# Causal masking of the SSD intra-chunk decay matrix, moved ahead of the exponential for prompt chunks and sample tokens

A Trainium2 kernel in Tile, reviewed for correctness before it was run.

## The reference

~~~python
import jax, jax.numpy as jnp
from jax import lax
import numpy as np
D_MODEL = 1024
BATCH = 1
SEQ = 512
DEPTH = 1
DEC_BATCH = 8
DEC_SEQ = 4
PAST_LEN = 4096
PAGE_SIZE = 128
SSD_EXPAND = 2
D_SSD = SSD_EXPAND * D_MODEL
SSD_HEADDIM = 64
SSD_HEADS = D_SSD // SSD_HEADDIM
SSD_GROUPS = 4
SSD_HPG = SSD_HEADS // SSD_GROUPS
D_STATE = 128
SSD_CONV = 4
SSD_CHUNK = 128
D_XBC = D_SSD + 2 * SSD_GROUPS * D_STATE
D_LRU = D_MODEL
LRU_BLOCKS = 8
LRU_BW = D_LRU // LRU_BLOCKS
LRU_CONV = 4
LRU_C = 8.0
D_FF = 3 * D_MODEL
FFN_CONV = 3
ALPHA = (2.0 * DEPTH) ** 0.25
BETA = (8.0 * DEPTH) ** -0.25
LN_EPS = 1e-5
RMS_EPS = 1e-6
D_IN = D_SSD + D_XBC + SSD_HEADS + 2 * D_LRU + 2 * D_MODEL
kernel_name = "hybrid_ssd_rglru_convffn_step"
def layer_norm(x, g, b):
    xf = x.astype(jnp.float32)
    mu = jnp.mean(xf, -1, keepdims=True)
    var = jnp.mean(jnp.square(xf - mu), -1, keepdims=True)
    return ((xf - mu) * lax.rsqrt(var + LN_EPS) * g + b).astype(x.dtype)
def rms_norm(x, g, dtype):
    xf = x.astype(jnp.float32)
    return (xf * lax.rsqrt(jnp.mean(jnp.square(xf), -1, keepdims=True) + RMS_EPS) * g).astype(dtype)
def causal_dwconv(u, buf, w, b):
    K = w.shape[0]
    L = u.shape[1]
    xp = jnp.concatenate([buf.astype(u.dtype), u], axis=1)
    y = b + sum(w[k] * xp[:, k:k + L] for k in range(K))
    return y, xp[:, L:]
def ssd_scan(x, dt, A, Bm, Cm, h0):
    f32 = jnp.float32
    b, L = x.shape[:2]
    Q = SSD_CHUNK if L % SSD_CHUNK == 0 else L
    nc = L // Q
    G, Hg, P, N = SSD_GROUPS, SSD_HPG, SSD_HEADDIM, D_STATE
    x = x.astype(f32).reshape(b, nc, Q, G, Hg, P)
    dt = dt.astype(f32).reshape(b, nc, Q, G, Hg)
    Bm = Bm.astype(f32).reshape(b, nc, Q, G, N)
    Cm = Cm.astype(f32).reshape(b, nc, Q, G, N)
    dA = dt * A.astype(f32).reshape(G, Hg)
    a_cs = jnp.cumsum(dA, axis=2)
    xdt = x * dt[..., None]
    seg = a_cs[:, :, :, None] - a_cs[:, :, None, :]
    causal = jnp.tril(jnp.ones((Q, Q), bool))[:, :, None, None]
    decay = jnp.exp(jnp.where(causal, seg, -jnp.inf))
    cb = jnp.einsum('bclgn,bcsgn->bclsg', Cm, Bm)
    y_diag = jnp.einsum('bclsg,bclsgh,bcsghp->bclghp', cb, decay, xdt)
    decay_to_end = jnp.exp(a_cs[:, :, -1:] - a_cs)
    states = jnp.einsum('bclgn,bclgh,bclghp->bcghpn', Bm, decay_to_end, xdt)
    chunk_decay = jnp.exp(a_cs[:, :, -1])
    def step(h, inp):
        s, d = inp
        return d[..., None, None] * h + s, h
    h_init = h0.astype(f32).reshape(b, G, Hg, P, N)
    h_last, h_prev = lax.scan(step, h_init,
                              (jnp.moveaxis(states, 1, 0), jnp.moveaxis(chunk_decay, 1, 0)))
    h_prev = jnp.moveaxis(h_prev, 0, 1)
    y_off = jnp.einsum('bclgn,bcghpn,bclgh->bclghp', Cm, h_prev, jnp.exp(a_cs))
    y = (y_diag + y_off).reshape(b, L, SSD_HEADS, P)
    return y, h_last.reshape(b, SSD_HEADS, P, N)
def ssd_branch(z, xbc, dt_raw, conv_buf, h0, conv_w, conv_b, dt_bias, a_log, d_skip, norm_g):
    xbc, new_buf = causal_dwconv(xbc, conv_buf, conv_w, conv_b)
    xbc = jax.nn.silu(xbc)
    b, L = xbc.shape[:2]
    GN = SSD_GROUPS * D_STATE
    xs = xbc[..., :D_SSD].reshape(b, L, SSD_HEADS, SSD_HEADDIM)
    Bm = xbc[..., D_SSD:D_SSD + GN].reshape(b, L, SSD_GROUPS, D_STATE)
    Cm = xbc[..., D_SSD + GN:].reshape(b, L, SSD_GROUPS, D_STATE)
    dt = jax.nn.softplus(dt_raw.astype(jnp.float32) + dt_bias)
    A = -jnp.exp(a_log.astype(jnp.float32))
    y, h_last = ssd_scan(xs, dt, A, Bm, Cm, h0)
    y = y + d_skip[:, None] * xs
    y = y.reshape(b, L, D_SSD) * jax.nn.silu(z)
    return rms_norm(y, norm_g, z.dtype), h_last.astype(h0.dtype), new_buf
def rglru_branch(xr, gy, conv_buf, h0, start_pos, conv_w, conv_b, wa, ba, wx, bx, lam):
    f32 = jnp.float32
    xr, new_buf = causal_dwconv(xr, conv_buf, conv_w, conv_b)
    b, L = xr.shape[:2]
    xb = xr.reshape(b, L, LRU_BLOCKS, LRU_BW)
    r = jax.nn.sigmoid(jnp.einsum('blnc,ncd->blnd', xb, wa) + ba).reshape(b, L, D_LRU).astype(f32)
    i = jax.nn.sigmoid(jnp.einsum('blnc,ncd->blnd', xb, wx) + bx).reshape(b, L, D_LRU).astype(f32)
    log_a = -LRU_C * r * jax.nn.softplus(-lam.astype(f32))
    a = jnp.exp(log_a)
    mult = jnp.sqrt(1.0 - jnp.exp(2.0 * log_a))
    first = (start_pos + jnp.arange(L)) == 0
    mult = jnp.where(first[None, :, None], 1.0, mult)
    u = mult * i * xr.astype(f32)
    u = u.at[:, 0].add(a[:, 0] * h0.astype(f32))
    def combine(c1, c2):
        a1, b1 = c1
        a2, b2 = c2
        return a1 * a2, a2 * b1 + b2
    _, h = lax.associative_scan(combine, (a, u), axis=1)
    y = h * jax.nn.gelu(gy.astype(f32))
    return y.astype(xr.dtype), h[:, -1].astype(h0.dtype), new_buf
def conv_ffn(x, buf, w_gate, w_up, conv_w, conv_b, w_down):
    g, new_buf = causal_dwconv(x @ w_gate, buf, conv_w, conv_b)
    h = jax.nn.gelu(g) * (x @ w_up)
    return h @ w_down, new_buf
def block(x, start_pos, ssd_h, ssd_buf, lru_h, lru_buf, ffn_buf, p):
    proj = x @ p['w_in']
    sizes = (D_SSD, D_XBC, SSD_HEADS, D_LRU, D_LRU, D_MODEL, D_MODEL)
    cuts = tuple(int(c) for c in np.cumsum(sizes)[:-1])
    z, xbc, dt_raw, lru_x, lru_y, g_ssd, g_lru = jnp.split(proj, cuts, axis=-1)
    y_ssd, ssd_h_new, ssd_buf_new = ssd_branch(
        z, xbc, dt_raw, ssd_buf, ssd_h, p['ssd_conv_w'], p['ssd_conv_b'], p['ssd_dt_bias'],
        p['ssd_a_log'], p['ssd_d'], p['ssd_norm_g'])
    y_lru, lru_h_new, lru_buf_new = rglru_branch(
        lru_x, lru_y, lru_buf, lru_h, start_pos, p['lru_conv_w'], p['lru_conv_b'],
        p['lru_wa'], p['lru_ba'], p['lru_wx'], p['lru_bx'], p['lru_lambda'])
    gate_ssd = jax.nn.sigmoid(g_ssd + p['b_gate'][:D_MODEL])
    gate_lru = jax.nn.sigmoid(g_lru + p['b_gate'][D_MODEL:])
    merged = gate_ssd * (y_ssd @ p['w_ssd_out']) + gate_lru * (y_lru @ p['w_lru_out'])
    x1 = layer_norm(ALPHA * x + merged @ p['w_o'], p['ln1_g'], p['ln1_b'])
    f, ffn_buf_new = conv_ffn(x1, ffn_buf, p['ffn_w_gate'], p['ffn_w_up'],
                              p['ffn_conv_w'], p['ffn_conv_b'], p['ffn_w_down'])
    y = layer_norm(ALPHA * x1 + f, p['ln2_g'], p['ln2_b'])
    return y, (ssd_h_new, ssd_buf_new, lru_h_new, lru_buf_new, ffn_buf_new)
def trunk(x, start_pos, ssd_h, ssd_buf, lru_h, lru_buf, ffn_buf, w):
    outs = [[] for _ in range(5)]
    for l in range(DEPTH):
        p = {k: v[l] for k, v in w.items()}
        x, new = block(x, start_pos, ssd_h[l], ssd_buf[l], lru_h[l], lru_buf[l], ffn_buf[l], p)
        for o, s in zip(outs, new):
            o.append(s)
    return x, tuple(jnp.stack(o) for o in outs)
def setup_inputs(seed: int = 0) -> dict:
    key = jax.random.key(seed)
    ks = iter(jax.random.split(key, 40))
    nrm = lambda shape, s: jax.random.normal(next(ks), shape, jnp.float32) * s
    unif = lambda shape, lo, hi: jax.random.uniform(next(ks), shape, jnp.float32, lo, hi)
    Dp = DEPTH
    dt0 = jnp.exp(unif((Dp, SSD_HEADS), np.log(1e-3), np.log(1e-1)))
    a0 = unif((Dp, D_LRU), 0.9, 0.999)
    return {
        'x_prompt': nrm((BATCH, SEQ, D_MODEL), 1.0),
        'x_sample': nrm((DEC_BATCH, DEC_SEQ, D_MODEL), 1.0),
        'state_ssd': nrm((Dp, DEC_BATCH, SSD_HEADS, SSD_HEADDIM, D_STATE), 0.1),
        'cache_ssd_conv': nrm((Dp, DEC_BATCH, SSD_CONV - 1, D_XBC), 1.0),
        'state_lru': nrm((Dp, DEC_BATCH, D_LRU), 0.5),
        'cache_lru_conv': nrm((Dp, DEC_BATCH, LRU_CONV - 1, D_LRU), 1.0),
        'cache_ffn_conv': nrm((Dp, DEC_BATCH, FFN_CONV - 1, D_FF), 1.0),
        'w_in': nrm((Dp, D_MODEL, D_IN), D_MODEL ** -0.5),
        'b_gate': nrm((Dp, 2 * D_MODEL), 0.01),
        'ssd_conv_w': nrm((Dp, SSD_CONV, D_XBC), SSD_CONV ** -0.5),
        'ssd_conv_b': nrm((Dp, D_XBC), 0.01),
        'ssd_dt_bias': dt0 + jnp.log(-jnp.expm1(-dt0)),
        'ssd_a_log': jnp.log(unif((Dp, SSD_HEADS), 1.0, 16.0)),
        'ssd_d': 1.0 + nrm((Dp, SSD_HEADS), 0.01),
        'ssd_norm_g': 1.0 + nrm((Dp, D_SSD), 0.01),
        'w_ssd_out': nrm((Dp, D_SSD, D_MODEL), BETA * D_SSD ** -0.5),
        'lru_conv_w': nrm((Dp, LRU_CONV, D_LRU), LRU_CONV ** -0.5),
        'lru_conv_b': nrm((Dp, D_LRU), 0.01),
        'lru_wa': nrm((Dp, LRU_BLOCKS, LRU_BW, LRU_BW), LRU_BW ** -0.5),
        'lru_ba': nrm((Dp, LRU_BLOCKS, LRU_BW), 0.01),
        'lru_wx': nrm((Dp, LRU_BLOCKS, LRU_BW, LRU_BW), LRU_BW ** -0.5),
        'lru_bx': nrm((Dp, LRU_BLOCKS, LRU_BW), 0.01),
        'lru_lambda': jnp.log(a0) - jnp.log1p(-a0),
        'w_lru_out': nrm((Dp, D_LRU, D_MODEL), BETA * D_LRU ** -0.5),
        'w_o': nrm((Dp, D_MODEL, D_MODEL), BETA * D_MODEL ** -0.5),
        'ln1_g': 1.0 + nrm((Dp, D_MODEL), 0.01),
        'ln1_b': nrm((Dp, D_MODEL), 0.01),
        'ffn_w_gate': nrm((Dp, D_MODEL, D_FF), D_MODEL ** -0.5),
        'ffn_w_up': nrm((Dp, D_MODEL, D_FF), BETA * D_MODEL ** -0.5),
        'ffn_conv_w': nrm((Dp, FFN_CONV, D_FF), FFN_CONV ** -0.5),
        'ffn_conv_b': nrm((Dp, D_FF), 0.01),
        'ffn_w_down': nrm((Dp, D_FF, D_MODEL), BETA * D_FF ** -0.5),
        'ln2_g': 1.0 + nrm((Dp, D_MODEL), 0.01),
        'ln2_b': nrm((Dp, D_MODEL), 0.01),
    }
def reference(x_prompt, x_sample, state_ssd, cache_ssd_conv, state_lru, cache_lru_conv,
              cache_ffn_conv, w_in, b_gate, ssd_conv_w, ssd_conv_b, ssd_dt_bias, ssd_a_log,
              ssd_d, ssd_norm_g, w_ssd_out, lru_conv_w, lru_conv_b, lru_wa, lru_ba, lru_wx,
              lru_bx, lru_lambda, w_lru_out, w_o, ln1_g, ln1_b, ffn_w_gate, ffn_w_up,
              ffn_conv_w, ffn_conv_b, ffn_w_down, ln2_g, ln2_b):
    w = dict(w_in=w_in, b_gate=b_gate, ssd_conv_w=ssd_conv_w, ssd_conv_b=ssd_conv_b,
             ssd_dt_bias=ssd_dt_bias, ssd_a_log=ssd_a_log, ssd_d=ssd_d, ssd_norm_g=ssd_norm_g,
             w_ssd_out=w_ssd_out, lru_conv_w=lru_conv_w, lru_conv_b=lru_conv_b, lru_wa=lru_wa,
             lru_ba=lru_ba, lru_wx=lru_wx, lru_bx=lru_bx, lru_lambda=lru_lambda,
             w_lru_out=w_lru_out, w_o=w_o, ln1_g=ln1_g, ln1_b=ln1_b, ffn_w_gate=ffn_w_gate,
             ffn_w_up=ffn_w_up, ffn_conv_w=ffn_conv_w, ffn_conv_b=ffn_conv_b,
             ffn_w_down=ffn_w_down, ln2_g=ln2_g, ln2_b=ln2_b)
    bp = x_prompt.shape[0]
    z_ssd = jnp.zeros((DEPTH, bp) + state_ssd.shape[2:], state_ssd.dtype)
    z_ssd_buf = jnp.zeros((DEPTH, bp) + cache_ssd_conv.shape[2:], cache_ssd_conv.dtype)
    z_lru = jnp.zeros((DEPTH, bp) + state_lru.shape[2:], state_lru.dtype)
    z_lru_buf = jnp.zeros((DEPTH, bp) + cache_lru_conv.shape[2:], cache_lru_conv.dtype)
    z_ffn_buf = jnp.zeros((DEPTH, bp) + cache_ffn_conv.shape[2:], cache_ffn_conv.dtype)
    y_prompt, (p_ssd, p_ssd_buf, p_lru, p_lru_buf, p_ffn_buf) = trunk(
        x_prompt, 0, z_ssd, z_ssd_buf, z_lru, z_lru_buf, z_ffn_buf, w)
    y_sample, (s_ssd, s_ssd_buf, s_lru, s_lru_buf, s_ffn_buf) = trunk(
        x_sample, PAST_LEN, state_ssd, cache_ssd_conv, state_lru, cache_lru_conv,
        cache_ffn_conv, w)
    return (y_prompt, y_sample, p_ssd, p_ssd_buf, p_lru, p_lru_buf, p_ffn_buf,
            s_ssd, s_ssd_buf, s_lru, s_lru_buf, s_ffn_buf)
_first_inputs = setup_inputs
def setup_inputs(seed=0):
    import zlib
    import numpy as np
    out = dict(_first_inputs(seed))
    spreads = {}
    factors = {'b_gate': 8.0,
     'ssd_conv_b': 3.382,
     'ssd_d': 8.0,
     'ssd_norm_g': 8.0,
     'lru_ba': 8.0,
     'lru_bx': 8.0,
     'ln1_g': 5.505,
     'ln1_b': 5.475,
     'ffn_conv_b': 8.0,
     'ln2_g': 5.456,
     'ln2_b': 5.68}
    for name, (base, spread) in spreads.items():
        noise = np.random.default_rng([zlib.crc32(name.encode()), seed]).standard_normal(out[name].shape)
        drawn = base * np.exp(spread * noise) if base else spread * noise
        out[name] = __import__('jax').numpy.asarray(drawn.astype(out[name].dtype))
    for name, factor in factors.items():
        out[name] = (out[name] * factor).astype(out[name].dtype)
    return out
_narrow_inputs = setup_inputs
def setup_inputs(seed=0):
    out = dict(_narrow_inputs(seed))
    wider = {'ssd_d': 7.59,
     'ssd_norm_g': 6.2,
     'lru_ba': 3.39,
     'ln1_g': 5.01,
     'ln1_b': 4.98,
     'ffn_conv_b': 5.19,
     'ln2_g': 6.17,
     'ln2_b': 6.14}
    for name, times in wider.items():
        mean = out[name].mean()
        out[name] = (mean + times * (out[name] - mean)).astype(out[name].dtype)
    return out
_drawn_inputs = setup_inputs
def setup_inputs(seed=0):
    import zlib
    import numpy as np
    out = dict(_drawn_inputs(seed))
    spreads = {}
    factors = {}
    for name, (base, spread) in spreads.items():
        noise = np.random.default_rng([zlib.crc32(name.encode()), seed]).standard_normal(out[name].shape)
        drawn = base * np.exp(spread * noise) if base else spread * noise
        out[name] = __import__('jax').numpy.asarray(drawn.astype(out[name].dtype))
    for name, factor in factors.items():
        out[name] = (out[name] * factor).astype(out[name].dtype)
    return out
~~~

## The kernel before

This version produced NaN or inf:

~~~text
NonfiniteError: dt.float32@ps_361_2178_set:[[512, 128], [1, 128]]_acted has 1912 nonfinite elements, 11.669921875%
~~~

Parts that the change does not touch are left out, as marked.

~~~python
from collections import deque
from contextlib import ExitStack
import numpy as np
import concourse.bass as bass
import concourse.tile as tile
from concourse import mybir
from concourse._compat import with_exitstack
F32 = mybir.dt.float32
F32R = mybir.dt.float32r
AF = mybir.ActivationFunctionType
ALU = mybir.AluOpType
P = 128
D = 1024
SEQ = 512
NB = 8
NS = 4
TOT = SEQ + NB * NS
HALVES = ((0, 256), (256, TOT))
G = 4
HPG = 8
KT = 8
NCH = SEQ // P
SC = NCH
ALPHA = 2.0 ** 0.25
LN_EPS = 1e-5
RMS_EPS = 1e-6
RAW4 = 3 + SEQ + NB * 7
RAW3 = 2 + SEQ + NB * 6
PARAMS = {}
def _lay(names):
    o = 0
    for n, w in names:
        PARAMS[n] = (o, w)
        o += w
    return o
NPAR = _lay((("cw", 24 * 4), ("cb", 24), ("lw", 8 * 4), ("lb", 8), ("fw", 24 * 3), ("fb", 24),
             ("ba", 8), ("bx", 8), ("lam", 8), ("bg", 16), ("ng", 16), ("dsk", 16),
             ("g1", 8), ("b1", 8), ("g2", 8), ("b2", 8), ("dtb", 32), ("alog", 32)))
CONSTS = {}
_o = 0
for _n, _w in (("ident", 128), ("incl", 128), ("strict", 128), ("ones", 128), ("incl_s", 128),
               ("strict_s", 128), ("hmask", 8), ("ind", 16), ("rowm", 8), ("colm", 256),
               ("bsel", 8), ("mean", 128), ("eps", 2)):
    CONSTS[_n] = (_o, _w)
    _o += _w
NCON = _o
def weight_list():
    names = [("dt", 0)]
    for g in range(G):
        names += [("C", g), ("B", g)] + [("xs", 4 * g + j) for j in range(4)]
    names += [("z", j) for j in range(16)]
    names += [("so", g, jj) for g in range(G) for jj in range(4)]
    for n in ("lx", "ly", "gs", "gl", "lo", "wo"):
        names += [(n, m) for m in range(8)]
    for n in ("ga", "up"):
        names += [(n, m) for m in range(24)]
    names += [("dn", q, m) for q in range(3) for m in range(8)]
    return names
WIDX = {n: i for i, n in enumerate(weight_list())}
@with_exitstack
def kernel_body(ctx: ExitStack, tc: tile.TileContext, xT, W, wab, par, con,
                                         csd, clru, cffn, slru, h0T,
                                         yT, o_pst, o_sst, o_csd, o_clru, o_cffn, o_lru):
    nc = tc.nc
    V, S, T, GP = nc.vector, nc.scalar, nc.tensor, nc.gpsimd
    ctx.enter_context(tc.manual_schedule())
    cp = ctx.enter_context(tc.tile_pool(name="cp", bufs=1))
    wp = ctx.enter_context(tc.tile_pool(name="wp", bufs=3))
    bp = ctx.enter_context(tc.tile_pool(name="bp", bufs=1))
    ps = ctx.enter_context(tc.tile_pool(name="ps", bufs=8, space=bass.MemoryType.PSUM))
    sctx = ExitStack()
    sp = sctx.enter_context(tc.tile_pool(name="sp", bufs=2))
    serial = [0]
    pools = {}
    def tail_pool():
        sctx.close()
        pools["t"] = ctx.enter_context(tc.tile_pool(name="tp", bufs=1))
    def nm(s):
        serial[0] += 1
        return f"{s}_{serial[0]}"
    def big(dt=F32):
        return bp.tile([P, TOT], dt, tag="n", name=nm("n"), bufs=44)
    def wide():
        return bp.tile([P, 576], F32, tag="w", name=nm("w"), bufs=5)
    def bank():
        return ps.tile([P, 512], F32, tag="ps", name=nm("ps"))
    def big2(dt=F32):
        return pools["t"].tile([P, TOT], dt, tag="n2", name=nm("n2"), bufs=16)
# ... lines 89 to 111 left out
    def fetch(i):
        if i < len(order):
            raw = wp.tile([P, KT, P], F32, tag="wr", name=nm("wr"), bufs=2)
            nc.sync.dma_start(raw, W[order[i][0]])
            state[i] = [raw]
    def split(i):
        if i < len(order):
            raw = state[i][0]
            hi = wp.tile([P, KT, P], F32R, tag="wh", name=nm("wh"))
            lo = wp.tile([P, KT, P], F32R, tag="wl", name=nm("wl"))
# ... lines 122 to 124 left out
    par_t = cp.tile([P, NPAR], F32, name="par_t")
    con_t = cp.tile([P, NCON], F32, name="con_t")
    def pa(n, i=0, w=1):
        return par_t[:, PARAMS[n][0] + i: PARAMS[n][0] + i + w]
    def cn(n):
        return con_t[:, CONSTS[n][0]: CONSTS[n][0] + CONSTS[n][1]]
    xh, xl = {}, {}
# ... lines 132 to 138 left out
    csd_t = cp.tile([P, 24, 1 + NB, 3], F32, name="csd_t")
    clru_t = cp.tile([P, 8, 1 + NB, 3], F32, name="clru_t")
    cffn_t = cp.tile([P, 24, 1 + NB, 2], F32, name="cffn_t")
    slru_t = cp.tile([P, 8, NB], F32, name="slru_t")
    def mm3(pt, w, xh_, xl_, ks, c0, c1, wk=None, start=True, stop=True):
        n = len(ks)
        for i, k in enumerate(ks):
            j = k if wk is None else wk[i]
            for q, (a, b) in enumerate(((w[0], xh_), (w[0], xl_), (w[1], xh_))):
                T.matmul(pt[:, :c1 - c0], a[:, j, :], b[k][:, c0:c1],
                         start=start and i == 0 and q == 0, stop=stop and i == n - 1 and q == 2)
# ... lines 150 to 156 left out
    KALL = list(range(KT))
    def std_slot(w, evac, end=None):
        for h, (c0, c1) in enumerate(HALVES):
            pt = bank()
            mm3(pt, w, xh, xl, KALL, c0, c1)
# ... lines 162 to 165 left out
    half_t = cp.tile([P, 24 * 5], F32, name="half_t")
    bh_t = cp.tile([P, 32], F32, name="bh_t")
    sp2 = cp.tile([P, 8], F32, name="sp2")
    dt_t = cp.tile([P, 5, 32], F32, name="dt_t")
    dA_t = cp.tile([P, 5, 32], F32, name="dA_t")
    ea_t = cp.tile([P, 5, 32], F32, name="ea_t")
    nac_t = cp.tile([P, 5, 32], F32, name="nac_t")
    dte_t = cp.tile([P, 5, 32], F32, name="dte_t")
    cd_t = cp.tile([P, NCH, 32], F32, name="cd_t")
    cds_t = cp.tile([P, NB, 32], F32, name="cds_t")
    ind_r = cp.tile([P, 16], F32R, name="ind_r")
    dg_h = cp.tile([P, HPG, P], F32R, name="dg_h")
    dg_l = cp.tile([P, HPG, P], F32R, name="dg_l")
    dg_s = cp.tile([P, HPG, 32], F32, name="dg_s")
    st_lru = cp.tile([P, 8, 9], F32, name="st_lru")
    ss = big()
    def softplus(out, v, n):
        w = [big()[:, :n] for i in range(4)]
        e, s, s2, p = w
        V.scalar_tensor_tensor(e, v, -1.0, v, op0=ALU.mult, op1=ALU.min)
        S.activation(e, e, AF.Exp)
        V.tensor_scalar(s, e, 2.0, None, op0=ALU.add)
        V.reciprocal(s, s)
# ... lines 189 to 196 left out
    def early_consts():
        V.tensor_scalar(half_t, par_t[:, :120], 0.5, None, op0=ALU.mult)
        V.tensor_scalar(bh_t[:, :16], par_t[:, PARAMS["ba"][0]: PARAMS["ba"][0] + 16], 0.5, None, op0=ALU.mult)
        V.tensor_scalar(bh_t[:, 16:], pa("bg", 0, 16), 0.5, None, op0=ALU.mult)
        V.tensor_copy(ind_r, cn("ind"))
    def lam_task():
        nl = bp.tile([P, 8], F32, tag="nl", name=nm("nl"), bufs=1)
# ... lines 204 to 206 left out
    def dt_slot(w):
        dtr, dts = big(), big()[:, 0:P]
        state["dt"] = (dtr, dts)
        for h, (c0, c1) in enumerate(HALVES):
            pt = bank()
            mm3(pt, w, xh, xl, KALL, c0, c1)
            if h == 0:
                S.activation(dtr[0:32, 0:256], pt[0:32, 0:256], AF.Copy)
            else:
                S.activation(dtr[0:32, 256:512], pt[0:32, 0:256], AF.Copy)
                S.activation(dts[0:32].rearrange("p (r t) -> p r t", r=4),
                             pt[0:32, None, 256:288].to_broadcast([32, 4, 32]), AF.Copy)
            hook()
    def dt1():
        pt = bank()
        dtr, dts = state.pop("dt")
        for c in range(5):
            T.transpose(pt[:, c * 32:(c + 1) * 32], dtr[0:32, c * P:(c + 1) * P] if c < 4 else dts[0:32],
                        cn("ident")[0:32, 0:32])
        v = big()[:, 0:160]
        V.tensor_tensor(v.rearrange("p (c h) -> p c h", c=5), pt[:, :160].rearrange("p (c h) -> p c h", c=5),
                        pa("dtb", 0, 32)[:, None, :].to_broadcast([P, 5, 32]), op=ALU.add)
        na = sp.tile([P, 32], F32, tag="na", name=nm("na"), bufs=1)
        S.activation(na, pa("alog", 0, 32), AF.Exp)
        dtf = dt_t.rearrange("p c h -> p (c h)")
        softplus(dtf, v, 160)
        V.scalar_tensor_tensor(dA_t, dt_t, -1.0, na[:, None, :].to_broadcast([P, 5, 32]),
                               op0=ALU.mult, op1=ALU.mult)
    def dt2():
        df = dA_t.rearrange("p c h -> p (c h)")
        pi, pe, pc, pa_ = bank(), bank(), bank(), bank()
        for pt, a, b in ((pi, "incl", "incl_s"), (pe, "strict", "strict_s")):
            T.matmul(pt[:, 0:128], cn(a), df[:, 0:128], start=True, stop=True)
            T.matmul(pt[:, 128:160], cn(b)[0:32, :], df[0:32, 128:160], start=True, stop=True)
        msk = big()[0:32, 0:256].rearrange("p (b h) -> p b h", b=NB)
        V.tensor_tensor(msk, dA_t[0:32, 4, None, :].to_broadcast([32, NB, 32]),
                        cn("rowm")[0:32, :, None].to_broadcast([32, NB, 32]), op=ALU.mult)
        T.matmul(pc[:, 0:128], cn("ones"), df[:, 0:128], start=True, stop=True)
        T.matmul(pc[:, 128:384], cn("ones")[0:32, :], msk.rearrange("p b h -> p (b h)"), start=True, stop=True)
        T.matmul(pa_[:, 0:128], df[:, 0:128], cn("incl"), start=True, stop=True)
        T.matmul(pa_[0:32, 128:160], df[0:32, 128:160], cn("incl_s")[0:32, 0:32], start=True, stop=True)
        S.activation(ea_t.rearrange("p c h -> p (c h)"), pi[:, :160], AF.Exp)
        V.tensor_scalar(nac_t.rearrange("p c h -> p (c h)"), pi[:, :160], -1.0, None, op0=ALU.mult)
        S.activation(dte_t.rearrange("p c h -> p (c h)"), pe[:, :160], AF.Exp)
        S.activation(cd_t.rearrange("p c h -> p (c h)"), pc[:, 0:128], AF.Exp)
        S.activation(cds_t.rearrange("p c h -> p (c h)"), pc[:, 128:384], AF.Exp)
        ac = big()[:, 0:160]
        ah = big(F32R)[:, 0:128]
# ... lines 255 to 258 left out
        V.tensor_tensor(al, ac[:, 0:128], ah.bitcast(F32), op=ALU.subtract)
        hm = cn("hmask")[:, :, None].to_broadcast([P, HPG, P])
        V.tensor_tensor(dg_h, ah.bitcast(F32)[:, None, :].to_broadcast([P, HPG, P]), hm, op=ALU.mult)
        V.tensor_tensor(dg_l, al[:, None, :].to_broadcast([P, HPG, P]), hm, op=ALU.mult)
        V.tensor_tensor(dg_s[0:32], ac[0:32, None, 128:160].to_broadcast([32, HPG, 32]),
                        cn("hmask")[0:32, :, None].to_broadcast([32, HPG, 32]), op=ALU.mult)
    def conv_slot(w, ntap, cache, wcol, bcol, finish):
        hl = ntap - 1
# ... lines 267 to 280 left out
    def conv_taps(raw, ntap, wcol, bcol, stage, finish):
# ... lines 282 to 285 left out
        v = wide()
        S.activation(v[:, :n], raw[:, 0:n], AF.Identity, scale=wcol[:, 0:1], bias=bcol)
        for k in range(1, ntap):
            V.scalar_tensor_tensor(v[:, :n], raw[:, k:k + n], wcol[:, k:k + 1], v[:, :n],
                                   op0=ALU.mult, op1=ALU.add)
        later(0, lambda: finish(v, n, hl, blk))
    def parts(t, hl, blk):
        return (t[:, 0:SEQ], t[:, hl + SEQ: hl + SEQ + NB * blk].rearrange("p (b s) -> p b s", s=blk)[:, :, 0:NS])
    def cols(t):
        return (t[:, 0:SEQ], t[:, SEQ:TOT].rearrange("p (b s) -> p b s", s=NS))
    xbc = {}
    def xbc_slot(key, m):
        def run(w):
            def finish(v, n, hl, blk):
                th = wide()
                S.activation(th[:, :n], v[:, :n], AF.Tanh)
                o = big()
                xbc[key] = o
                for a, b, c in zip(cols(o), parts(th, hl, blk), parts(v, hl, blk)):
                    V.scalar_tensor_tensor(a, b, 1.0, c, op0=ALU.add, op1=ALU.mult)
            conv_slot(w, 4, csd_t[:, m], half_t[:, 4 * m:4 * m + 4], half_t[:, 96 + m:97 + m], finish)
        return run
    hstate = {}
    def bc_h(ap, n=64):
        return ap[:, :, None].to_broadcast([ap.shape[0], HPG, n])
    def v3(ap):
        return ap.rearrange("p (h q) -> p h q", h=HPG)
    def unit(g, c):
        hs = slice(8 * g, 8 * g + 8)
        L = {}
        tk = slice(c * P, (c + 1) * P)
        def s1():
            px, pb, p1, p2 = bank(), bank(), bank(), bank()
            B, C = xbc["B", g], xbc["C", g]
            for j in range(4):
                T.transpose(px[:, j * P:(j + 1) * P], xbc["xs", 4 * g + j][:, tk], cn("ident"))
            T.transpose(pb[:, 0:P], B[:, tk], cn("ident"))
            T.matmul(pb[:, P:2 * P], B[:, tk], C[:, tk], start=True, stop=True)
            li = ind_r[:, 4 * c + g: 4 * c + g + 1].to_broadcast([P, P])
            for q, pt in enumerate((p1, p2)):
                for d, t in enumerate((dg_h, dg_l)):
                    T.matmul(pt, li, t[:, 4 * q:4 * q + 4, :].rearrange("p h l -> p (h l)"),
                             start=d == 0, stop=d == 1)
            xdt = sp.tile([P, 512], F32, tag="xdt", name=nm("xdt"), bufs=1)
            V.tensor_tensor(v3(xdt), v3(px), bc_h(dt_t[:, c, hs]), op=ALU.mult)
            xde = sp.tile([P, 512], F32, tag="xde", name=nm("xde"), bufs=1)
            GP.tensor_tensor(v3(xde), v3(xdt), bc_h(dte_t[:, c, hs]), op=ALU.mult)
            bt = sp.tile([P, P], F32, tag="bt", name=nm("bt"))
            S.activation(bt, pb[:, 0:P], AF.Copy)
            cm = sp.tile([P, P], F32, tag="cm", name=nm("cm"))
            V.tensor_tensor(cm, pb[:, P:2 * P], cn("incl"), op=ALU.mult)
            E = sp.tile([P, HPG, P], F32, tag="E", name=nm("E"), bufs=1)
            for h in range(HPG):
                pt = (p1, p2)[h // 4]
                S.activation(E[:, h, :], pt[:, (h % 4) * P:(h % 4 + 1) * P], AF.Exp,
                             bias=nac_t[:, c, 8 * g + h: 8 * g + h + 1])
            V.scalar_tensor_tensor(E, E, 1.0, cm[:, None, :].to_broadcast([P, HPG, P]),
                                   op0=ALU.min, op1=ALU.mult)
            L.update(xdt=xdt, xde=xde, bt=bt, E=E)
        def s2():
            if c:
                py = bank()
                T.matmul(py, xbc["C", g][:, tk], hstate[g], start=True, stop=True)
                y = sp.tile([P, 512], F32, tag="y", name=nm("y"), bufs=1)
                V.tensor_tensor(v3(y), v3(py), bc_h(ea_t[:, c, hs]), op=ALU.mult)
                L.update(y=y)
            pst = bank()
            T.matmul(pst, L["bt"], L["xde"], start=True, stop=True)
            if c:
                GP.tensor_tensor(v3(hstate[g]), v3(hstate[g]), bc_h(cd_t[:, c, hs]), op=ALU.mult)
                V.tensor_tensor(hstate[g], hstate[g], pst, op=ALU.add)
            else:
                hstate[g] = sp.tile([P, 512], F32, tag="hst", name=nm("hst"))
                V.tensor_copy(hstate[g], pst)
            if c == NCH - 1:
                later(2, lambda: nc.sync.dma_start(o_pst[:, 512 * g:512 * (g + 1)], hstate[g]))
        def s3():
            pd = bank()
            for h in range(HPG):
                T.matmul(pd[:, 64 * h:64 * h + 64], L["E"][:, h, :], L["xdt"][:, 64 * h:64 * h + 64],
                         start=True, stop=True)
            if c:
                V.tensor_tensor(L["y"], L["y"], pd, op=ALU.add)
            else:
                L["y"] = sp.tile([P, 512], F32, tag="y", name=nm("y"), bufs=1)
                S.activation(L["y"], pd, AF.Copy)
        def s4():
            pt = bank()
            for j in range(4):
                T.transpose(pt[:, j * P:(j + 1) * P], L["y"][:, j * P:(j + 1) * P], cn("ident"))
            for j in range(4):
                m = 4 * g + j
                x = xbc["xs", m]
                V.scalar_tensor_tensor(x[:, tk], x[:, tk], pa("dsk", m), pt[:, j * P:(j + 1) * P],
                                       op0=ALU.mult, op1=ALU.add)
        return [s1, s2, s3, s4]
    def sample_unit(g):
        hs = slice(8 * g, 8 * g + 8)
        L = {}
        tk = slice(SEQ, TOT)
        def s0():
            B, C = xbc["B", g], xbc["C", g]
            for n, t in [("B", B)] + [(j, xbc["xs", 4 * g + j]) for j in range(4)]:
                r = sp.tile([P, P], F32, tag="rep", name=nm("rep"), bufs=5)
                GP.tensor_copy(r.rearrange("p (r t) -> p r t", r=4), t[:, None, tk].to_broadcast([P, 4, 32]))
                L["r", n] = r
            cm = sp.tile([P, NB, 32], F32, tag="cmk", name=nm("cmk"), bufs=1)
            V.tensor_tensor(cm, C[:, None, tk].to_broadcast([P, NB, 32]),
                            cn("colm").rearrange("p (b t) -> p b t", b=NB), op=ALU.mult)
            L["cm"] = cm
            loadh(0)
        def loadh(q):
            h0 = sp.tile([P, 2, 512], F32, tag="h0", name=nm("h0"), bufs=2)
            nc.sync.dma_start(h0, h0T[g, :, 2 * q:2 * q + 2, :])
            L["h0", q] = h0
        def s1():
            loadh(1)
            px, pb, p1 = bank(), bank(), bank()
            B, C = xbc["B", g], xbc["C", g]
            for j in range(4):
                T.transpose(px[:, j * P:(j + 1) * P], L["r", j], cn("ident"))
            T.transpose(pb[:, 0:P], L["r", "B"], cn("ident"))
            T.matmul(pb[0:32, P:P + 32], B[:, tk], C[:, tk], start=True, stop=True)
            T.matmul(p1[0:32, 0:256], cn("ind")[0:32, g:g + 1].to_broadcast([32, 32]),
                     dg_s[0:32].rearrange("p h l -> p (h l)"), start=True, stop=True)
            xdt = sp.tile([P, 512], F32, tag="xdt", name=nm("xdt"), bufs=1)
            V.tensor_tensor(v3(xdt), v3(px), bc_h(dt_t[:, SC, hs]), op=ALU.mult)
            xde = sp.tile([P, 512], F32, tag="xde", name=nm("xde"), bufs=1)
            GP.tensor_tensor(v3(xde), v3(xdt), bc_h(dte_t[:, SC, hs]), op=ALU.mult)
            xk = sp.tile([P, 512], F32R, tag="xk", name=nm("xk"), bufs=1)
            S.activation(xk, xde, AF.Copy)
            V.tensor_tensor(xk[64:128], xde[64:128], xk.bitcast(F32)[64:128], op=ALU.subtract)
            bk = sp.tile([P, P], F32R, tag="bk", name=nm("bk"), bufs=1)
            S.activation(bk, pb[:, 0:P], AF.Copy)
            for r in (32, 96):
                V.tensor_tensor(bk[r:r + 32], pb[r:r + 32, 0:P], bk.bitcast(F32)[r:r + 32], op=ALU.subtract)
            bm = sp.tile([P, NB, P], F32R, tag="E", name=nm("bm"), bufs=1)
            V.tensor_tensor(bm, bk.bitcast(F32)[:, None, :].to_broadcast([P, NB, P]),
                            cn("rowm")[:, :, None].to_broadcast([P, NB, P]), op=ALU.mult)
            cb = sp.tile([P, P], F32, tag="cm", name=nm("cb"))
            V.tensor_tensor(cb[0:32, 0:32], pb[0:32, P:P + 32], cn("incl_s")[0:32, 0:32], op=ALU.mult)
            E = sp.tile([P, HPG, 32], F32, tag="Es", name=nm("Es"), bufs=1)
            for h in range(HPG):
                S.activation(E[0:32, h, :], p1[0:32, 32 * h:32 * h + 32], AF.Exp,
                             bias=nac_t[0:32, SC, 8 * g + h: 8 * g + h + 1])
            V.scalar_tensor_tensor(E[0:32], E[0:32], 1.0, cb[0:32, None, 0:32].to_broadcast([32, HPG, 32]),
                                   op0=ALU.min, op1=ALU.mult)
            L.update(xdt=xdt, xk=xk, bm=bm, E=E, py=None)
        def s2(q):
            def run():
                if q == 0:
                    L["py"] = bank()
                h0 = L["h0", q]
                for i in range(2):
                    b = 2 * q + i
                    T.matmul(L["py"][0:32, :], L["cm"][:, b, :], h0[:, i, :], start=b == 0, stop=b == NB - 1)
                pst = []
                for i in range(2):
                    pt = bank()
                    T.matmul(pt, L["bm"][:, 2 * q + i, :], L["xk"], start=True, stop=True)
                    pst.append(pt)
                for i in range(2):
                    b = 2 * q + i
                    GP.tensor_tensor(v3(h0[:, i, :]), v3(h0[:, i, :]), bc_h(cds_t[:, b, hs]), op=ALU.mult)
                    V.tensor_tensor(h0[:, i, :], h0[:, i, :], pst[i], op=ALU.add)
                def store():
                    nc.sync.dma_start(o_sst[g, :, 2 * q:2 * q + 2, :], h0)
                    if q < 2:
                        loadh(q + 2)
                later(0, store)
            return run
        def s3():
            pd = bank()
            for h in range(HPG):
                T.matmul(pd[0:32, 64 * h:64 * h + 64], L["E"][0:32, h, :], L["xdt"][0:32, 64 * h:64 * h + 64],
                         start=True, stop=True)
            y = sp.tile([P, 512], F32, tag="y", name=nm("y"), bufs=1)
            V.tensor_tensor(v3(y[0:32]), v3(L["py"][0:32, :]), bc_h(ea_t[0:32, SC, hs]), op=ALU.mult)
            V.tensor_tensor(y[0:32], y[0:32], pd[0:32], op=ALU.add)
            L["y"] = y
        def s4():
            pt = bank()
            for j in range(4):
                T.transpose(pt[:, j * 32:(j + 1) * 32], L["y"][0:32, j * P:(j + 1) * P], cn("ident")[0:32, 0:32])
            for j in range(4):
                m = 4 * g + j
                x = xbc["xs", m]
                V.scalar_tensor_tensor(x[:, tk], x[:, tk], pa("dsk", m), pt[:, j * 32:(j + 1) * 32],
                                       op0=ALU.mult, op1=ALU.add)
        return [s0, s1] + [s2(q) for q in range(4)] + [s3, s4]
    def group_tasks(g):
        t = sample_unit(g)
# ... lines 478 to 502 left out
    def so_slot(g, jj):
        def run(w):
            ks = [4 * g + k for k in range(4)]
            for h, (c0, c1) in enumerate(HALVES):
                for i in range(2):
                    j = 2 * jj + i
# ... lines 509 to 524 left out
    def wab_load(m):
        raw = bp.tile([P, 2, P], F32, tag="wabr", name=nm("wabr"), bufs=1)
        nc.sync.dma_start(raw, wab[m])
        hi = bp.tile([P, 2, P], F32R, tag="wabh", name=nm("wabh"), bufs=1)
        lo = bp.tile([P, 2, P], F32R, tag="wabl", name=nm("wabl"), bufs=1)
# ... lines 530 to 543 left out
    def gates(m, xr, h_, l_):
        r, i = (big(), big()) if m < 4 else (big2(), big2())
        for q, (o, b0) in enumerate(((r, 0), (i, 8))):
            for c0, c1 in HALVES:
                pt = bank()
                mm3(pt, wabs[m], [h_], [l_], [0], c0, c1, wk=[q])
                S.activation(o[:, c0:c1], pt[:, :c1 - c0], AF.Tanh, scale=0.5, bias=bh_t[:, b0 + m:b0 + m + 1])
        S.activation(r, r, AF.Tanh, scale=sp2[:, m:m + 1], bias=sp2[:, m:m + 1])
        V.scalar_tensor_tensor(i, i, 1.0, xr, op0=ALU.add, op1=ALU.mult)
        V.tensor_scalar(r, r, 1e-30, None, op0=ALU.max)
# ... lines 554 to 569 left out
    def lru_scan(m):
        def run():
# ... lines 572 to 578 left out
            tmp = bp.tile([P, NB], F32, tag="lt", name=nm("lt"), bufs=2)
# ... lines 580 to 591 left out
    def rms_task():
        q_t["q"] = big()
        for c0, c1 in HALVES:
            pt = bank()
            T.matmul(pt[:, :c1 - c0], cn("ones"), ss[:, c0:c1], start=True, stop=True)
            S.activation(q_t["q"][:, c0:c1], pt[:, :c1 - c0], AF.Sqrt, scale=1.0 / 512, bias=cn("eps")[:, 0:1])
        V.reciprocal(q_t["q"], q_t["q"])
    def gs_slot(m):
        def run(w):
            def evac(h, c0, c1, pt):
                n = c1 - c0
                th = wide()
                S.activation(th[:, :n], pt[:, :n], AF.Tanh, scale=0.5, bias=bh_t[:, 16 + m:17 + m])
                V.scalar_tensor_tensor(acc[m][:, c0:c1], th[:, :n], 1.0, acc[m][:, c0:c1],
                                       op0=ALU.add, op1=ALU.mult)
# ... lines 607 to 611 left out
    def gl_slot(m):
        def run(w):
            tl = big()
            tls[m] = tl
            def evac(h, c0, c1, pt):
                S.activation(tl[:, c0:c1], pt[:, :c1 - c0], AF.Tanh, scale=0.5, bias=bh_t[:, 24 + m:25 + m])
            def end():
                V.tensor_scalar(tl, tl, 0.5, 0.5, op0=ALU.mult, op1=ALU.add)
            std_slot(w, evac, end)
        return run
    def lo_slot(m):
        def run(w):
            tl = tls.pop(m)
            a = acc.pop(m)
            for h, (c0, c1) in enumerate(HALVES):
                pt = bank()
                mm3(pt, w, rh, rl, KALL, c0, c1)
# ... lines 629 to 640 left out
    def add_sum(key, m, src, c0, c1):
        if m == 0:
            sums[key] = pools["t"].tile([P, 288], F32, tag="sm", name=nm("sm"), bufs=4)
# ... lines 644 to 656 left out
    def norm_tasks(key, r, h, gname, bname, out):
        c0, c1 = HALVES[h]
        n = c1 - c0
        L = {}
        def mean():
            pm = bank()
            T.matmul(pm[:, :n], cn("mean"), sums[key, h][:, :n], start=True, stop=True)
            for m in range(8):
                V.tensor_tensor(r[m][:, c0:c1], r[m][:, c0:c1], pm[:, :n], op=ALU.subtract)
                if m == 0:
                    L["s"] = pools["t"].tile([P, 288], F32, tag="sm", name=nm("sm"), bufs=4)
                    S.activation(L["s"][:, :n], r[m][:, c0:c1], AF.Square)
                else:
                    sq = pools["t"].tile([P, 288], F32, tag="sq", name=nm("sq"), bufs=2)
                    S.activation(sq[:, :n], r[m][:, c0:c1], AF.Square)
                    GP.tensor_tensor(L["s"][:, :n], L["s"][:, :n], sq[:, :n], op=ALU.add)
        def var():
            pv = bank()
            T.matmul(pv[:, :n], cn("mean"), L["s"][:, :n], start=True, stop=True)
            sd = pools["t"].tile([P, 288], F32, tag="sm", name=nm("sm"), bufs=4)
            S.activation(sd[:, :n], pv[:, :n], AF.Sqrt, bias=cn("eps")[:, 1:2])
            V.reciprocal(sd[:, :n], sd[:, :n])
            L["sd"] = sd
        def scale(m):
            def run():
                x = r[m][:, c0:c1]
                V.tensor_tensor(x, x, L["sd"][:, :n], op=ALU.mult)
                S.activation(x, x, AF.Identity, scale=pa(gname, m), bias=pa(bname, m))
                out(m, c0, c1)
            return run
        return [mean, var] + [scale(m) for m in range(8)]
    vh, vl = {}, {}
    def out1(m, c0, c1):
# ... lines 690 to 730 left out
    def up_slot(m):
        def run(w):
            pts = []
            for h, (c0, c1) in enumerate(HALVES):
                pt = bank()
                mm3(pt, w, vh, vl, KALL, c0, c1)
# ... lines 737 to 773 left out
    def dn_slot(q, m):
        def run(w):
            ks = [8 * q + k for k in range(8)]
            for h, (c0, c1) in enumerate(HALVES):
                pt = bank()
                mm3(pt, w, hh, hl_, ks, c0, c1, wk=KALL)
# ... lines 780 to 863 left out
    NF = 4
# ... lines 865 to 889 left out
    fetch(1)
    split(0)
    nc.gpsimd.dma_start(csd_t, csd)
    nc.gpsimd.dma_start(clru_t, clru)
    nc.gpsimd.dma_start(cffn_t, cffn)
    nc.gpsimd.dma_start(slru_t, slru)
    early_consts()
    split(1)
    fetch(2)
    for i in range(len(order)):
        for fn in marks.get(i, []):
            fn()
        split(i + 2)
        fetch(i + 3)
        order[i][1](state.pop(i))
    while hooks:
        hook()
    for fn in marks.get(len(order), []):
        fn()
    while hooks:
        hook()
    nc.sync.dma_start(o_csd, csd_t.rearrange("p m b s -> p (m b s)"))
    nc.sync.dma_start(o_clru, clru_t.rearrange("p m b s -> p (m b s)"))
    nc.sync.dma_start(o_cffn, cffn_t.rearrange("p m b s -> p (m b s)"))
    nc.sync.dma_start(o_lru, st_lru.rearrange("p m b -> p (m b)"))
def _consts():
    c = np.zeros((P, NCON), np.float32)
    def put(n, a):
        o, w = CONSTS[n]
        c[:a.shape[0], o:o + w] = a
    i = np.arange(P)
    put("ident", np.eye(P))
    put("incl", i[:, None] <= i[None, :])
    put("strict", i[:, None] > i[None, :])
    put("ones", np.ones((P, P)))
    t = i % 32
    same = (t[:, None] // NS) == (t[None, :] // NS)
    put("incl_s", same & (t[:, None] <= t[None, :]))
    put("strict_s", same & (t[:, None] > t[None, :]))
    put("hmask", (i[:, None] % HPG) == np.arange(HPG)[None, :])
    cg = np.arange(16)
    put("ind", ((i[:, None] // 32) == cg[None, :] // 4) & ((i[:, None] % 32) // HPG == cg[None, :] % 4))
    put("rowm", (t[:, None] // NS) == np.arange(NB)[None, :])
    put("colm", np.tile((np.arange(32)[None, :] // NS == np.arange(NB)[:, None]).reshape(1, 256), (P, 1)))
    put("mean", np.full((P, P), 1.0 / D))
    put("eps", np.tile(np.array([[16 * RMS_EPS, LN_EPS]]), (P, 1)))
    return c
def kernel(**inputs):
    import concourse.bacc as bacc
    from concourse.bass_utils import run_bass_kernel_spmd
    A = {k: np.asarray(v) for k, v in inputs.items()}
    w = {k: v[0] for k, v in A.items() if not k.startswith("x_")}
    def chan(a):
        return np.ascontiguousarray(a.reshape(-1, P).T)
    def tiles(a, cols):
        return a[:, cols].reshape(-1, P, len(range(*cols.indices(a.shape[1])))).transpose(1, 0, 2)
    x = np.concatenate([A["x_prompt"].reshape(SEQ, D), A["x_sample"].reshape(NB * NS, D)], 0)
    xT = np.ascontiguousarray(x.T.reshape(KT, P, TOT).transpose(1, 0, 2))
    win = w["w_in"]
    z0, x0, d0, lx0, ly0, gs0, gl0 = 0, 2048, 5120, 5152, 6176, 7200, 8224
    base = {"xs": x0, "B": x0 + 2048, "C": x0 + 2560, "z": z0, "lx": lx0, "ly": ly0, "gs": gs0, "gl": gl0}
    names = weight_list()
    W = np.zeros((len(names), P, KT, P), np.float32)
    for i, n in enumerate(names):
        if n[0] == "dt":
            W[i, :, :, :32] = tiles(win, slice(d0, d0 + 32))
        elif n[0] in base:
            o = base[n[0]] + P * n[1]
            W[i] = tiles(win, slice(o, o + P))
        elif n[0] == "so":
            a = w["w_ssd_out"][512 * n[1]:512 * n[1] + 512, 256 * n[2]:256 * n[2] + 256]
            W[i] = a.reshape(4, P, 2, P).transpose(1, 2, 0, 3).reshape(P, KT, P)
        elif n[0] == "dn":
            W[i] = tiles(w["ffn_w_down"][1024 * n[1]:1024 * n[1] + 1024], slice(P * n[2], P * n[2] + P))
        else:
            a = {"lo": "w_lru_out", "wo": "w_o", "ga": "ffn_w_gate", "up": "ffn_w_up"}[n[0]]
            W[i] = tiles(w[a], slice(P * n[1], P * n[1] + P))
    wab = np.ascontiguousarray(np.stack([w["lru_wa"], w["lru_wx"]], 2))
    par = np.zeros((P, NPAR), np.float32)
    def put(n, a):
        o, wd = PARAMS[n]
        par[:, o:o + wd] = a
    for n, k, b in (("cw", "ssd_conv_w", "cb"), ("lw", "lru_conv_w", "lb"), ("fw", "ffn_conv_w", "fb")):
        a = w[k]
        put(n, a.reshape(a.shape[0], -1, P).transpose(2, 1, 0).reshape(P, -1))
        put(b, chan(w[k[:-1] + "b"]))
    put("ba", chan(w["lru_ba"]))
    put("bx", chan(w["lru_bx"]))
    put("lam", chan(w["lru_lambda"]))
    put("bg", chan(w["b_gate"]))
    put("ng", chan(w["ssd_norm_g"]))
    put("dsk", chan(np.repeat(w["ssd_d"], 64)))
    for n, k in (("g1", "ln1_g"), ("b1", "ln1_b"), ("g2", "ln2_g"), ("b2", "ln2_b")):
        put(n, chan(w[k]))
    put("dtb", np.tile(w["ssd_dt_bias"][None, :], (P, 1)))
    put("alog", np.tile(w["ssd_a_log"][None, :], (P, 1)))
    def cache(a):
        b, r, c = a.shape
        o = np.zeros((P, c // P, 1 + b, r), np.float32)
        o[:, :, 1:] = a.reshape(b, r, c // P, P).transpose(3, 2, 0, 1)
        return o
    arrays = {
        "xT": xT, "W": W, "wab": wab, "par": par, "con": _consts(),
        "csd": cache(w["cache_ssd_conv"]), "clru": cache(w["cache_lru_conv"]),
        "cffn": cache(w["cache_ffn_conv"]),
        "slru": np.ascontiguousarray(w["state_lru"].reshape(NB, 8, P).transpose(2, 1, 0)),
        "h0T": np.ascontiguousarray(w["state_ssd"].reshape(NB, G, 512, P).transpose(1, 3, 0, 2)),
    }
    outs = {"yT": (P, KT, TOT), "o_pst": (P, 2048), "o_sst": (G, P, NB, 512), "o_csd": (P, 24 * 27),
            "o_clru": (P, 8 * 27), "o_cffn": (P, 24 * 18), "o_lru": (P, 72)}
    nc = bacc.Bacc("TRN2", target_bir_lowering=False, num_devices=1)
    args = [nc.dram_tensor(n, a.shape, mybir.dt.from_np(a.dtype), kind="ExternalInput").ap()
            for n, a in arrays.items()]
    args += [nc.dram_tensor(n, s, F32, kind="ExternalOutput").ap() for n, s in outs.items()]
    with tile.TileContext(nc) as tc:
        kernel_body(tc, *args)
    r = run_bass_kernel_spmd(nc, [arrays], core_ids=[0]).results[0]
    y = np.ascontiguousarray(r["yT"].transpose(2, 1, 0)).reshape(TOT, D)
    def rows(a, nt, nr):
        a = a.reshape(P, nt, 9, nr).transpose(2, 3, 1, 0).reshape(9, nr, nt * P)
        a = np.ascontiguousarray(a)
        return a[None, 0:1], a[None, 1:]
    p_ssd = np.ascontiguousarray(r["o_pst"].T).reshape(1, 1, 32, 64, P)
    s_ssd = np.ascontiguousarray(r["o_sst"].transpose(2, 0, 3, 1)).reshape(1, NB, 32, 64, P)
    pb, sb = rows(r["o_csd"], 24, 3)
    plb, slb = rows(r["o_clru"], 8, 3)
    pf, sf = rows(r["o_cffn"], 24, 2)
    lr = np.ascontiguousarray(r["o_lru"].reshape(P, 8, 9).transpose(2, 1, 0)).reshape(9, D)
    return (y[None, :SEQ], y[SEQ:].reshape(NB, NS, D), p_ssd, pb, lr[None, 0:1], plb, pf,
            s_ssd, sb, lr[None, 1:], slb, sf)
~~~

## The change

The decay matrix exp(a_cs[l] − a_cs[s]) is only wanted for s ≤ l, but the exponential was taken over the whole square and overflowed on the other side. The change adds a constant of −1e30 at the excluded positions while moving the cumulative sums from PSUM into `E`, so that the exponential gives 0 there and stays at or below about 1 elsewhere. `E` is then multiplied directly by the C·B product still held in PSUM. The clamp and the masked copy `cm`/`cb` go away, and two constants, `neg` and `neg_s`, join the constant table.

~~~diff
--- before.py
+++ after.py
@@ -39,9 +39,9 @@
 CONSTS = {}
 _o = 0
 for _n, _w in (("ident", 128), ("incl", 128), ("strict", 128), ("ones", 128), ("incl_s", 128),
                ("strict_s", 128), ("hmask", 8), ("ind", 16), ("rowm", 8), ("colm", 256),
-               ("bsel", 8), ("mean", 128), ("eps", 2)):
+               ("bsel", 8), ("mean", 128), ("neg", 128), ("neg_s", 32), ("eps", 2)):
     CONSTS[_n] = (_o, _w)
     _o += _w
 NCON = _o
 def weight_list():
@@ -331,17 +331,15 @@
             xde = sp.tile([P, 512], F32, tag="xde", name=nm("xde"), bufs=1)
             GP.tensor_tensor(v3(xde), v3(xdt), bc_h(dte_t[:, c, hs]), op=ALU.mult)
             bt = sp.tile([P, P], F32, tag="bt", name=nm("bt"))
             S.activation(bt, pb[:, 0:P], AF.Copy)
-            cm = sp.tile([P, P], F32, tag="cm", name=nm("cm"))
-            V.tensor_tensor(cm, pb[:, P:2 * P], cn("incl"), op=ALU.mult)
             E = sp.tile([P, HPG, P], F32, tag="E", name=nm("E"), bufs=1)
+            for q, pt in enumerate((p1, p2)):
+                V.tensor_tensor(E[:, 4 * q:4 * q + 4, :], pt.rearrange("p (h l) -> p h l", h=4),
+                                cn("neg")[:, None, :].to_broadcast([P, 4, P]), op=ALU.add)
             for h in range(HPG):
-                pt = (p1, p2)[h // 4]
-                S.activation(E[:, h, :], pt[:, (h % 4) * P:(h % 4 + 1) * P], AF.Exp,
-                             bias=nac_t[:, c, 8 * g + h: 8 * g + h + 1])
-            V.scalar_tensor_tensor(E, E, 1.0, cm[:, None, :].to_broadcast([P, HPG, P]),
-                                   op0=ALU.min, op1=ALU.mult)
+                S.activation(E[:, h, :], E[:, h, :], AF.Exp, bias=nac_t[:, c, 8 * g + h: 8 * g + h + 1])
+            V.tensor_tensor(E, E, pb[:, None, P:2 * P].to_broadcast([P, HPG, P]), op=ALU.mult)
             L.update(xdt=xdt, xde=xde, bt=bt, E=E)
         def s2():
             if c:
                 py = bank()
@@ -421,16 +419,15 @@
                 V.tensor_tensor(bk[r:r + 32], pb[r:r + 32, 0:P], bk.bitcast(F32)[r:r + 32], op=ALU.subtract)
             bm = sp.tile([P, NB, P], F32R, tag="E", name=nm("bm"), bufs=1)
             V.tensor_tensor(bm, bk.bitcast(F32)[:, None, :].to_broadcast([P, NB, P]),
                             cn("rowm")[:, :, None].to_broadcast([P, NB, P]), op=ALU.mult)
-            cb = sp.tile([P, P], F32, tag="cm", name=nm("cb"))
-            V.tensor_tensor(cb[0:32, 0:32], pb[0:32, P:P + 32], cn("incl_s")[0:32, 0:32], op=ALU.mult)
             E = sp.tile([P, HPG, 32], F32, tag="Es", name=nm("Es"), bufs=1)
+            V.tensor_tensor(E[0:32], p1[0:32, 0:256].rearrange("p (h l) -> p h l", h=HPG),
+                            cn("neg_s")[0:32, None, :].to_broadcast([32, HPG, 32]), op=ALU.add)
             for h in range(HPG):
-                S.activation(E[0:32, h, :], p1[0:32, 32 * h:32 * h + 32], AF.Exp,
+                S.activation(E[0:32, h, :], E[0:32, h, :], AF.Exp,
                              bias=nac_t[0:32, SC, 8 * g + h: 8 * g + h + 1])
-            V.scalar_tensor_tensor(E[0:32], E[0:32], 1.0, cb[0:32, None, 0:32].to_broadcast([32, HPG, 32]),
-                                   op0=ALU.min, op1=ALU.mult)
+            V.tensor_tensor(E[0:32], E[0:32], pb[0:32, None, P:P + 32].to_broadcast([32, HPG, 32]), op=ALU.mult)
             L.update(xdt=xdt, xk=xk, bm=bm, E=E, py=None)
         def s2(q):
             def run():
                 if q == 0:
@@ -931,8 +928,10 @@
     put("ind", ((i[:, None] // 32) == cg[None, :] // 4) & ((i[:, None] % 32) // HPG == cg[None, :] % 4))
     put("rowm", (t[:, None] // NS) == np.arange(NB)[None, :])
     put("colm", np.tile((np.arange(32)[None, :] // NS == np.arange(NB)[:, None]).reshape(1, 256), (P, 1)))
     put("mean", np.full((P, P), 1.0 / D))
+    put("neg", np.where(i[:, None] > i[None, :], -1e30, 0.0))
+    put("neg_s", np.where(same & (t[:, None] <= t[None, :]), 0.0, -1e30)[:, :32])
     put("eps", np.tile(np.array([[16 * RMS_EPS, LN_EPS]]), (P, 1)))
     return c
 def kernel(**inputs):
     import concourse.bacc as bacc
~~~

## The check

The check is the build for the chip, then a run in the instruction-level simulator with its race detector on. The run must end, and the outputs must be finite and agree with the reference within bounds. The ways it can end:

A. it passes
B. a data race: two accesses to the same memory (SBUF, PSUM or DRAM) that nothing orders, a PSUM bank conflict among them
C. a semaphore race: a wait that different increments can meet, or an increment or clear that is not ordered with a wait and can change what the wait sees
D. deadlock or hang: instructions wait on each other for ever, whether the build finds the cycle, the simulator stops, or the run times out
E. NaN or inf turns up in an output or on the way
F. wrong values: finite, but they differ from the reference by more than the check allows
G. a read of memory that was never written or still holds another tile's data, or an access out of bounds
H. the build refuses the kernel: no space, an operand or instruction that the hardware rules do not allow, or a check of the builder such as low-precision accumulation
I. the chip stops the program with an error

## The review, before the run

**Mask orientation.** In `unit`, `p1` and `p2` hold a_cs[l] on every partition, and `nac_t` supplies −a_cs[s] per partition. The wanted region is s ≤ l. `neg` is −1e30 where `i[:, None] > i[None, :]`, that is s > l, the exact complement of `incl`. `neg_s` is 0 exactly where `incl_s` was 1, cut to 32 columns, which matches its width of 32 in `CONSTS`. `put` and `cn` both use the computed offsets, so `eps` moves consistently.

**Numerics.** −1e30 plus a sum and a bias of a few hundred stays a finite −1e30, and Exp gives 0. On kept positions the exponent is ≤ 0 up to rounding. With |a_cs| near 330 and a hi/lo split keeping about 22 bits, the error is about 1e-4, so losing the `min` with 1.0 costs nothing visible. 0 times a finite `pb` is 0. The reported inf came from an Exp that read a PSUM tile of row pitch 512 over 128 columns. That is the chunk loop, and it is now covered. The sample loop gets the same treatment.

**Shapes and operands.**
- `pt.rearrange("p (h l) -> p h l", h=4)` is [128,4,128], matching `E[:, 4*q:4*q+4, :]`.
- `p1[0:32, 0:256]` with h=8 is [32,8,32], matching `E[0:32]`.
- Each vector instruction has one PSUM input (`pt`, `p1` or `pb`) and one SBUF input. The Trainium skill's page on PSUM allows one.
- Every `pb` region read was written: [128,128] by the matmul in `unit`, [0:32, P:P+32] in `sample_unit`.

**PSUM order.** `px`, `pb`, `p1`, `p2` are allocated and last used inside the same `s1`, so the peak of live banks at any `bank()` call is unchanged. `pb` is read by ScalarE (`bt`) and by VectorE. The VectorE read now follows the Exps, which follow `bt` on the same in-order engine, so the two reads of that bank cannot overlap. In the sample path `bk` is copied before the Exps in the same way.

**`E` reuse.** `E` has one slot, shared with `bm`. Its first writer is now VectorE instead of ScalarE. The wait is on earlier PE reads in `s3` or `s2(q)`, all earlier in program order, so no cycle arises. The in-place Exp and in-place multiply use identical patterns for input and output.

**SBUF space, the least trusted place.** `con_t` grows by 160 floats, 640 B per partition. Dropping the `cm` tag frees 1024 B, but in `sp`, which closes before the tail pool opens, so the tail phase gains nothing from it. Counts with the visible tiles:
- `cp`: about 27.5 KB.
- `wp`: 8192 + 12288 + 12288 = 32768.
- `bp`: 44×2176 + 5×2304 + about 3.2 KB = 110432.
- `tp`: 16×2176 + 4×1152 + 2×1152 = 41728.

The sum is about 212,450 B. The skill's SBUF page gives 224 − 16, about 208 KiB. It fits with a few hundred B left, provided the omitted lines add no other tag. The `sp` phase is near 201.5 KB (30,848 B for `sp` after the cut), comfortably inside.

**The rest of the kernel.** The earlier run stopped at the Exp, so RG-LRU, norms and FFN were not shown to be finite by that run. The visible guards look sound: `tensor_scalar(r, r, 1e-30, ..., max)`, eps inside each Sqrt before `reciprocal`, and Exp of min(−v, v) in `softplus`. `dte_t`, `ea_t` and `cd_t` take exponentials of non-positive sums. The old clamp already turned inf into 1 and then 0, so downstream values are essentially what they were.

Chances: A 0.74, B 0.02, C 0.01, D 0.02, E 0.07, F 0.05, G 0.02, H 0.06, I 0.01.

Forecast: A

## The result

The version passed the check.

## Why

The failed run points at the prompt-chunk exponential. Its message gives a PSUM operand, `[[512, 128], [1, 128]]`, with 1912 nonfinite elements. That is exactly 11.669921875% of the 16384 elements in a 128 by 128 block. In the old loop `S.activation(E[:, h, :], pt[...], AF.Exp, bias=nac_t[...])` formed a_cs[l] − a_cs[s] over the whole square. Where s > l the difference is positive. fp32 exp overflows past roughly 88, and a chunk sums 128 steps of dt times a rate of up to 16. The later `min` with 1.0 and multiply by a zero of `cm` made the product finite again, but the check also refuses an inf on the way.

**The mask acts before Exp.** `V.tensor_tensor(E[:, 4 * q:4 * q + 4, :], ..., op=ALU.add)` puts −1e30 where `i[:, None] > i[None, :]`. Partition is s and column is l, because `nac_t` is the per-partition bias. Exp therefore gives 0 there. A transposed comparison would have left the overflow in place and zeroed wanted entries. A modest constant such as −30 would not have covered large differences. Adding the mask after Exp would have repeated the old failure.

**Kept positions need no clamp.** For s ≤ l each step of `dA_t` is negative, so the exponent is at most 0 up to rounding between the `dg_h`/`dg_l` matmuls and `nac_t`. The result can exceed 1 only by the effect of that rounding, and the outputs agreed within bounds.

**The sample mask must do two jobs.** `neg_s` is zero only where `same & (t[:, None] <= t[None, :])`, so it also blanks other sequences. With `incl_s` gone from this product, a purely triangular mask would have mixed sequences and given wrong values.

**`pb` is read by two engines.** ScalarE copies `pb[:, 0:P]` into `bt`. VectorE reads `pb[:, None, P:2 * P]` in the final multiply. That multiply depends on the Exps through `E`, and the Exps follow the `bt` copy on ScalarE. In `sample_unit` the `bk` copy precedes the Exps in the same way. Each new VectorE instruction takes one PSUM input; multiplying two PSUM tiles together would have broken that.

**One slot of `E`.** `E` and `bm` share a `bufs=1` tag. `s3` or `s2(q)` must read the old tile before the next first write. The change swaps the first writer's engine but not the code order.

**Space.** `neg` and `neg_s` add 640 B to `con_t`. By the visible tiles the tail phase comes to about 212,424 B. The build accepted it; the true margin depends on lines left out.

The evidence does not separate the parts. The sample mask alone, the prompt mask alone, and the new mask with the clamp kept were not run. No run above shows the old sample Exp overflowing, and with four tokens per sequence it may never have.

## On a chip

The simulator pass does not settle what the chip's Exp returns at −1e30, nor how far its accuracy differs. The Trainium skill's page "ScalarE activation tables: per-element evaluation and per-set limits" says inputs beyond a threshold use a saturation cubic and that exp is shipped with an error bound of 400 ulp, but it does not give that cubic's coefficients. A run on a chip is not shown.

## The review in hindsight

The forecast was right. The deciding step was the orientation check: `p1` and `p2` vary by column l, `nac_t` by partition s, and `neg` is the complement of `incl`. Together with the finite −1e30, that closed the only fault a run had shown. The `pb` ordering argument was also made from the code rather than assumed.

Two smaller steps were looser than they read. The review identified the failing instruction by its row pitch of 512 and 128 columns, but the copy of `pb[:, 0:P]` into `bt` and the Exp of `pc[:, 0:128]` into `cd_t` have the same pattern; it is the overflow argument, with a positive exponent where s > l, that picks out the chunk-loop Exp. The figures "near 330" and "about 22 bits" were stated without derivation, and nothing printed gives the width kept by the `F32R` split. Dropping the clamp needs the kept exponents to be non-positive up to a rounding error that is small beside 1; the passing run agrees with that, but no printed line bounds the error. The SBUF sum was done with real numbers and correctly made conditional on the omitted lines, which is as far as the visible code allows.

## What to carry to other kernels

Where a triangular or block mask guards an exponential, apply it before the exponential: a clamp followed by a zero hides the inf from the output but not from a check on intermediates, and a multiply by zero without the clamp turns the inf into NaN. When a mask moves from a multiply by 0/1 to an additive constant, check that its zero region equals the old one region, including any block condition, and that the constant stays finite and dominates the largest possible difference. When the multiply then reads PSUM directly, recount the PSUM inputs per instruction and find the dependency that keeps the other engine's read of the same bank earlier.
